# A change to a kernel

A Trainium2 kernel in raw Bass. Each change is traced through the code before it is run; then its result is given, and at the end why.

## The inputs

From the reference program:

~~~python
D_MODEL = 1024
BATCH = 1
SEQ = 512
DEPTH = 1
CHUNK = 64
Q_BLOCK = 128
N_MEM = 256
MIX_WIDTH = D_MODEL
FOX_WIDTH = MIX_WIDTH // 2
HGRN_WIDTH = MIX_WIDTH - FOX_WIDTH
FOX_HEAD_DIM = 64
FOX_HEADS = FOX_WIDTH // FOX_HEAD_DIM
HGRN_KEY_DIM = 128
HGRN_HEADS = HGRN_WIDTH // HGRN_KEY_DIM
HGRN_VAL_DIM = HGRN_WIDTH // HGRN_HEADS
X_HEADS = 4
X_HEAD_DIM = D_MODEL // X_HEADS
D_FF = 4 * D_MODEL
EPS = 1e-6
SPLITS = (FOX_WIDTH, FOX_WIDTH, FOX_WIDTH, FOX_HEADS, HGRN_WIDTH, HGRN_WIDTH, HGRN_WIDTH, HGRN_WIDTH)
IN_COLS = sum(SPLITS)
DEPTH_2 = 2
GRID_W = 64
POOL_WINDOWS = (2, 4, 8, 16)
N_POOL_GROUPS = 4
POOL_GROUP_DIM = D_MODEL // 8
POOL_DIM = N_POOL_GROUPS * POOL_GROUP_DIM
ATT_HEADS = 8
ATT_KV_HEADS = 2
ATT_HEAD_DIM = D_MODEL // 16
ATT_Q_DIM = ATT_HEADS * ATT_HEAD_DIM
ATT_KV_DIM = ATT_KV_HEADS * ATT_HEAD_DIM
ROPE_THETA = 10000.0
EVEN_IN_DIM = POOL_DIM + ATT_Q_DIM + 2 * ATT_KV_DIM
EVEN_MIX_DIM = POOL_DIM + ATT_Q_DIM
MLSTM_HEADS = 8
CONV_K = 5
def setup_inputs(seed=0):
    out = dict(first_inputs(seed))
    for name, value in second_inputs(seed + 1).items():
        if name != "x":
            out[name + "_2"] = value
    return out
def setup_inputs(seed=0):
    import zlib
    import numpy as np
    out = dict(_drawn_inputs(seed))
    spreads = {}
    factors = {'norm_mix_g': 3.332,
     'hgrn_lb_logits': 8.0,
     'hgrn_norm_g': 6.187,
     'norm_x_g': 8.0,
     'norm_mem_g': 8.0,
     'norm_ff_g': 2.985,
     'ev_b_pool_2': 6.106,
     'ev_q_gain_2': 8.0,
     'ev_k_gain_2': 8.0,
     'od_conv_b_2': 25.502}
    for name, (base, spread) in spreads.items():
        noise = np.random.default_rng([zlib.crc32(name.encode()), seed]).standard_normal(out[name].shape)
        drawn = base * np.exp(spread * noise) if base else spread * noise
        out[name] = __import__('jax').numpy.asarray(drawn.astype(out[name].dtype))
    for name, factor in factors.items():
        out[name] = (out[name] * factor).astype(out[name].dtype)
    return out
~~~

## The kernel

This version passes the check below. Parts that the changes do not touch are left out, as marked.

~~~python
from contextlib import ExitStack
import numpy as np
import concourse.bass as bass
from concourse import mybir
F32 = mybir.dt.float32
F32R = mybir.dt.float32r
BF16 = mybir.dt.bfloat16
U32 = mybir.dt.uint32
ALU = mybir.AluOpType
ACT = mybir.ActivationFunctionType
AX = mybir.AxisListType.X
P = 128
D = 1024
S = 512
KC = D // P
# ... lines 16 to 18 left out
UC = 256
# ... lines 20 to 27 left out
WINDOWS = (2, 4, 8, 16)
# ... lines 29 to 39 left out
    at = {}
    def stage(name):
        at[name] = (len(units), sum(u[5] for u in units))
# ... lines 43 to 148 left out
POOL_STEPS = sum(g + 2 for g in range(len(WINDOWS)))
# ... lines 150 to 155 left out
def halves(count):
    return 2 * count
# ... lines 158 to 162 left out
def bass_block_pair(nc, a, out):
    BASE = 16512
    top = [0]
    def place(name, shape, dt, offset=None):
        size = int(np.prod(shape[1:])) * (2 if dt == BF16 else 4)
        if offset is None:
            offset = top[0]
            top[0] += -(-size // 32) * 32
        return nc.alloc_sbuf_tensor_at(name, shape, dt, offset=BASE + offset), offset
# ... lines 172 to 177 left out
    uH, UHOFF = place("uH", [P, KC, S], F32R)
# ... lines 179 to 192 left out
    R, ROFF = [], []
# ... lines 194 to 204 left out
    AR = top[0]
# ... lines 206 to 249 left out
    ke = [place(f"ke{o}", [P, S], F32R, UHOFF + 2048 * o)[0] for o in range(4)]
# ... lines 251 to 258 left out
    gb = place("gb", [P, HG_H, S], F32, UHOFF + 8192)[0]
# ... lines 260 to 287 left out
    evq = place("evq", [P, 5, S], F32, AR + 8704)[0]
# ... lines 289 to 297 left out
    gqe = [place(f"gqe{o}", [P, S], F32R, UHOFF + 8192 + 2048 * o)[0] for o in range(4)]
    gqd = [place(f"gqd{o}", [P, S], F32R, ULOFF + 8192 + 2048 * o)[0] for o in range(4)]
# ... lines 300 to 302 left out
    gs = place("gs", [P, 5, S], F32, UHOFF)[0]
# ... lines 304 to 312 left out
    for i in range(4):
        offset = [ULOFF + 5120 * i] * TB
        for j in range(1, TB):
            offset[j] = offset[j - 1] + 512 * (TB - j + 1 if i % 2 == 0 else j)
        if i == 3:
# ... lines 318 to 323 stand in the diff
    lrow = place("lrow", [64, S], F32, ROFF[0])[0]
    Frow = place("Frow", [64, S], F32, ROFF[1])[0]
    Mrow = place("Mrow", [64, S], F32, SQOFF[0])[0]
# ... lines 327 to 336 left out
    with ExitStack() as ctx:
        ps = [ctx.enter_context(nc.psum_tensor(f"ps{i}", [P, S], F32)) for i in range(8)]
# ... lines 339 to 345 left out
        def sem(name):
            return ctx.enter_context(nc.semaphore(name))
        raw_in = [sem(f"raw_in{i}") for i in range(2)]
        w_hi, w_lo = sem("w_hi"), sem("w_lo")
# ... lines 350 to 359 left out
        gstep = sem("gstep")
# ... lines 361 to 377 left out
        relu_done, silu_done = sem("relu_done"), sem("silu_done")
        e_ms, e_root, e_inv = sem("e_ms"), sem("e_root"), sem("e_inv")
        e_bc, e_first, e_x = sem("e_bc"), sem("e_first"), sem("e_x")
# ... lines 381 to 387 stand in the diff
        gain_in, c_y, c_silu, o_sig = sem("gain_in"), sem("c_y"), sem("c_silu"), sem("o_sig")
        r_sel, r_ln, r_rows, r_em, r_tr, r_cols = (
            sem("r_sel"), sem("r_ln"), sem("r_rows"), sem("r_em"), sem("r_tr"), sem("r_cols"))
        mrow_out, bc_in = sem("mrow_out"), [sem(f"bc_in{i}") for i in range(BC_RING)]
        l_qk, l_w, l_a, l_wm, l_o, l_h = sem("l_qk"), sem("l_w"), sem("l_a"), sem("l_wm"), sem("l_o"), sem("l_h")
        n_sq, n_sum, n_rs, n_h, n_tr, n_g = (
            sem("n_sq"), sem("n_sum"), sem("n_rs"), sem("n_h"), sem("n_tr"), sem("n_g"))
# ... lines 395 to 404 left out
        def _(sp):
            def load(n, value=None, src=None):
                w, k0, kc, c0, c, _ = UNITS[n]
                if n >= 2:
                    sp.wait_ge(w_lo, halves((n if value is None else value) - 1))
                if src is None:
                    src = weight_view(w)[:, k0:k0 + kc, c0:c0 + c]
                sp.dma_start(raw[n % 2][:, 0:kc, 0:c], src).then_inc(raw_in[n % 2], 16)
# ... lines 413 to 527 left out
        def _(pool):
            def low(n, value=None):
                _, _, kc, _, c, _ = UNITS[n]
                pool.wait_ge(w_hi, (n if value is None else value) + 1)
                for k0, k1 in ((0, kc // 2), (kc // 2, kc)):
                    nc.gpsimd.tensor_tensor(wL[n % 2][:, k0:k1, 0:c], raw[n % 2][:, k0:k1, 0:c],
                                            wH[n % 2][:, k0:k1, 0:c].bitcast(F32), ALU.subtract).then_inc(w_lo, 1)
            def lows(first, last):
                for n in range(first, last):
                    low(n)
            def second_low(name, n):
                pool.wait_ge(inv_done, NORMS[name] + 1)
                low(n)
            def odd_lows(name, hi, lo, shifted=True):
                q0 = Q0[name + "_norm"]
                for j in ODD:
                    pool.wait_ge(op_hi, q0 + j + 1)
                    src = R[j // 2 % 2][:] if shifted else norm_tile(j)
                    nc.gpsimd.tensor_tensor(lo[:, j, :], src, hi[:, j, :].bitcast(F32), ALU.subtract).then_inc(odd_lo, 1)
            lows(0, AT["out"][0] + 1)
            for h in range(HG_H):
                for l, L in enumerate(HG_LEVELS):
# ... lines 550 to 557 left out
                    if h == 0 and l == 5:
                        low(AT["out"][0] + 1)
            lows(AT["out"][0] + 2, AT["xo"][0] + 1)
# ... lines 561 to 564 left out
            lows(AT["xo"][0] + 1, AT["ff1"][0])
            n0 = AT["ff1"][0]
            low(n0)
            second_low("ff1", n0 + 1)
            odd_lows("ff1", uH, uL, shifted=False)
            lows(n0 + 2, n0 + 8)
            with pool.Fori(1, 4) as i:
                for u in range(8):
                    low(n0 + u, i * 8 + (n0 + u))
            n = AT["ev_in"][0]
            low(n)
            pool.wait_ge(e_inv, 1)
            lows(n + 1, n + 3)
            for half in range(2):
                nc.gpsimd.memset(gvp[:, half, :, 0:64].bitcast(F32), 0.0)
                nc.gpsimd.memset(gvp[:, half, :, 128:192].bitcast(F32), 0.0)
                nc.gpsimd.memset(gvp[:, half, :, 256:320].bitcast(F32), 0.0).then_inc(g_pad, 1)
# ... lines 582 to 594 stand in the diff
            def inverse_sums(o):
                pool.wait_ge(g_inv, o + 1)
                if o:
# ... lines 598 to 603 left out
            for grp, w in enumerate(WINDOWS):
# ... lines 605 to 607 left out
                src, half = pu[:, grp, :], 1
                for lev in range(grp + 1):
                    n_out = S + 16 - 2 * half + 1
                    if g:
                        pool.wait_ge(gstep, g)
                    dst = pw[lev % 2]
                    nc.gpsimd.tensor_tensor(dst[:, 0:n_out], src[:, 0:n_out], src[:, half:half + n_out], ALU.add).then_inc(gstep, 1)
                    g += 1
                    src, half = dst[:], 2 * half
                off = 8 - w // 2
                pool.wait_ge(gstep, g)
                nc.gpsimd.tensor_tensor(pd[:, grp, :], src[:, off:off + S], icnt[:, grp, :], ALU.mult).then_inc(gstep, 1)
                g += 1
                pool.wait_ge(gstep, g)
                nc.gpsimd.tensor_tensor(pd[:, grp, :], pd[:, grp, :], pu[:, grp, 8:8 + S], ALU.subtract).then_inc(p_done, 1)
            inverse_sums(2)
            inverse_sums(3)
            def gated_ffn(layer):
                n0 = AT[f"ff2_{layer}"][0]
                low(n0)
                second_low(f"ff2_{layer}", n0 + 1)
                odd_lows(f"ff2_{layer}", uH, uL)
                lows(n0 + 2, n0 + 34)
            lows(AT["ev_out"][0] + 1, AT["ff2_0"][0])
            gated_ffn(0)
            n = AT["od_in"][0]
# ... lines 634 to 640 stand in the diff
                hv = slice(h * P, (h + 1) * P)
                pool.wait_ge(n_sq, h + 1)
                pool.wait_ge(gstep, POOL_STEPS + h + 1)
                nc.gpsimd.tensor_tensor(hs[:, :, hv], hs[:, :, hv], mo[:, :, hv], ALU.mult).then_inc(n_g, 1)
# ... lines 645 to 650 stand in the diff
                    nc.gpsimd.affine_select(out=diag, in_=diag, compare_op=ALU.is_ge, fill=0.0, base=0,
                                            pattern=[[sign, P]], channel_multiplier=-sign).then_inc(l_wm, 1)
                hv = slice(h * P, (h + 1) * P)
                nc.gpsimd.tensor_tensor(mo[:, :, hv], mo[:, :, hv],
                                        hgain[:, hv].rearrange("p (a c) -> p a c", a=1).to_broadcast([P, TB, P]),
                                        ALU.mult).then_inc(gstep, 1)
                if h in (0, 3, 5):
                    low(n + 11 + h // 2)
# ... lines 659 to 663 left out
            lows(AT["od_out"][0] + 1, AT["ff2_1"][0])
            gated_ffn(1)
        @block.scalar
        def _(act):
# ... lines 668 to 672 left out
            def high(n, i=None, du=0, db=0):
# ... lines 674 to 679 left out
                nc.scalar.activation(wH[n % 2][:, 0:kc, 0:c], raw[n % 2][:, 0:kc, 0:c], ACT.Copy).then_inc(w_hi, 1)
# ... lines 681 to 716 left out
            def high_op(q, dstH, src, wait, bias=None):
                act.wait_ge(*wait)
                if bias is None:
                    nc.scalar.activation(dstH, src, ACT.Copy).then_inc(op_hi, 1)
                else:
                    nc.scalar.activation(dstH, src, ACT.Identity, bias=bias).then_inc(op_hi, 1)
# ... lines 723 to 731 left out
            def shared_highs(name, unit, shift=None, to=hnH):
                odd0 = len(ODD) * SHARED.index(name)
                for j in range(KC):
                    tq[0] += 1
                    src, bias, ready = norm_tile(j), None if shift is None else shift(j), (op_t, tq[0])
                    if j in ODD and shift is not None:
# ... lines 738 to 740 left out
                        chain(nc.scalar.activation(R[j // 2 % 2][:], src, ACT.Identity, bias=bias))
                        src, bias, ready = R[j // 2 % 2][:], None, (op_t, tq[0])
                    high_op(Q0[name + "_norm"] + j, to[:, j, :], src, ready, bias)
                    if j == ODD[-1]:
                        high(unit)
            def attention(kind, beside={}):
# ... lines 747 to 750 left out
                for s in range(ns + 7 + late):
# ... lines 752 to 760 left out
                    if 0 <= t < ns:
# ... lines 762 to 766 left out
                        nc.scalar.activation(pT[h % 2][:, 0:nj, i * P:(i + 1) * P],
                                             ps[6 + (c["step0"] + t) % 2][:, 0:nj * P].rearrange("p (j t) -> p j t", j=nj),
                                             ACT.Copy).then_inc(pt_done, 1)
                    if s in beside:
                        beside[s]()
                    for o in outputs(kind, s - 5 - late):
                        act.wait_ge(pv_done, c["pv0"] + (o + 1 if kind == "cross" else 2 * o + 2))
                        nc.scalar.activation(uH[:, c["col0"] + o, :], ps[OUT_BANK[kind] + o % 2][:], ACT.Copy).then_inc(op_hi, 1)
            def cross_attention():
# ... lines 776 to 778 left out
                for s in range(ns + 8):
                    g = step0 + s
                    t = s - 3
                    if 0 <= t < ns:
# ... lines 783 to 786 left out
                        nc.scalar.activation(xpH[h % 2][:, :, i * P:(i + 1) * P],
                                             ps[6 + (step0 + t) % 2][:, 0:M_MEM].rearrange("p (j t) -> p j t", j=2),
                                             ACT.Copy).then_inc(pt_done, 1)
# ... lines 790 to 797 left out
                    if s >= 9 and s % 2 == 1:
                        o = (s - 9) // 2
                        act.wait_ge(pv_done, pv0 + o + 1)
                        nc.scalar.activation(uH[:, o, :], ps[CROSS_BANK[o % 2]][:], ACT.Copy).then_inc(op_hi, 1)
            def grid_attention(beside):
                step0 = ATT["grid"]["step0"]
                ns = GA_H * TB
                for s in range(ns + 10):
                    g = step0 + s
                    t = s - 3
                    if 0 <= t < ns:
# ... lines 809 to 812 left out
                        nc.scalar.activation(gpH[h % 2][:, :, i * P:(i + 1) * P],
                                             ps[6 + (step0 + t) % 2][:].rearrange("p (j t) -> p j t", j=TB),
                                             ACT.Copy).then_inc(pt_done, 1)
# ... lines 816 to 821 left out
                    if s - 1 in SUMS_STEP:
# ... lines 823 to 826 left out
                        nc.scalar.activation(gsc[:], ps[SUMS_BANK[o]][:], ACT.Copy).then_inc(g_sc, 1)
                    if s in beside:
                        beside[s]()
                    if s >= 16 and s % 8 == 0:
                        o = s // 8 - 2
                        act.wait_ge(g_out, o + 1)
                        nc.scalar.activation(uH[:, 4 + o, :], gout[:], ACT.Copy).then_inc(op_hi, 1)
# ... lines 834 to 836 left out
            def fox_attention():
                ns = FOX_H * TB
                for s in range(ns + 7):
                    t = s - 3
                    if 0 <= t < ns:
# ... lines 842 to 845 left out
                        nc.scalar.activation(probs(t // TB, t % TB), ps[6 + t % 2][:, 0:w].rearrange("p (b t) -> p b t", t=P),
                                             ACT.Copy).then_inc(pt_done, 1)
# ... lines 848 to 867 left out
                    if s == 29:
                        act.wait_ge(h_in, 16)
                        nc.scalar.activation(hsum[:], hraw[:], ACT.Copy).then_inc(h_cast, 1)
                    if s >= ns:
                        first_decays(s - ns)
                    for o in outputs("fox", s - 5):
                        act.wait_ge(pv_done, 2 * o + 2)
                        nc.scalar.activation(uH[:, o, :], ps[o % 2][:], ACT.Copy).then_inc(op_hi, 1)
            def decays_high(h):
# ... lines 877 to 879 left out
                nc.scalar.activation(lnH[h % 2][:], ps[4][:].rearrange("p (c d) -> p c d", c=TB), ACT.Copy).then_inc(h_lh, 1)
            def decay(h, g):
# ... lines 882 to 889 left out
                if g < 8:
                    to = dd[h % 2][:, 4 * (g // 4):4 * (g // 4) + 4, g % 4 * P:(g % 4 + 1) * P]
                    src = ps[4 + (g + 1) % 2][:].rearrange("p (l t) -> p l t", l=4)
                else:
                    if h:
                        act.wait_ge(h_kd, h)
                    to, src = ed[:], ps[5][:]
                nc.scalar.activation(to, src, ACT.Exp).then_inc(h_e, 1)
# ... lines 898 to 906 left out
            for name, r0, count in rows:
                src = a[name]
                nd = len(src.shape)
                flat = {1: "a -> a", 2: "a b -> (a b)", 3: "a b c -> (a b c)"}[nd]
                src = src if nd == 1 else src.rearrange(flat)
                act.dma_start(vrow[r0:r0 + count, :], src.rearrange("(r m) -> r m", m=P)).then_inc(vec_in, 16)
# ... lines 913 to 927 left out
            for x in (6, 7):
                act.wait_ge(x_tr, x + 1)
                nc.scalar.activation(xT[:, X_ORDER[x], :], ps[X_ORDER[x]][:], ACT.Copy).then_inc(x_last, 1)
# ... lines 931 to 936 left out
            def heads_high(x):
# ... lines 938 to 940 left out
                nc.scalar.activation((qd, kdd)[x // 4][o][64:128, :], ps[x % 4][64:128, :], ACT.Copy, scale=scale).then_inc(f_hi, 1)
# ... lines 942 to 954 left out
            for h in range(HG_H):
# ... lines 956 to 961 left out
                if h:
                    act.wait_ge(h_o, h)
                    nc.scalar.activation(ho[:, h - 1, :], ps[(h - 1) % 2][:], ACT.Copy).then_inc(h_os, 1)
# ... lines 965 to 967 left out
                nc.scalar.activation(kdT[:], ps[6][:, 0:384].rearrange("p (c d) -> p c d", c=3), ACT.Copy).then_inc(h_kts, 1)
# ... lines 969 to 973 left out
            nc.scalar.activation(ho[:, HG_H - 1, :], ps[(HG_H - 1) % 2][:], ACT.Copy).then_inc(h_os, 1)
# ... lines 975 to 1019 left out
            def first_unit():
# ... lines 1021 to 1024 left out
                for c in range(2):
                    act.wait_ge(relu_done, c + 1)
                    nc.scalar.activation(hnH[:, c, :], T[(q0 + c) % 2][:], ACT.Copy).then_inc(op_hi, 1)
            def squared_relu(i, last=False, first=0):
                for u in range(first, 8):
# ... lines 1030 to 1038 left out
                    if u < 4:
                        for c in range(2):
                            act.wait_ge(blk_taken, i * 16 + (t0 + 2 * u + c + 1))
                            nc.scalar.activation(hnH[:, 2 * u + c, :], T[(q0 + c) % 2][:], ACT.Copy).then_inc(op_hi, 1)
# ... lines 1043 to 1055 left out
            def head_norm_square(p):
# ... lines 1057 to 1061 left out
                nc.scalar.activation(gs[:, j, :], evq[:, j, :], ACT.Square).then_inc(g_sq, 1)
# ... lines 1063 to 1074 left out
            high(n + 4)
            head_norm_square(4)
            head_norm_roots((3, 4))
# ... lines 1078 to 1084 stand in the diff
                act.wait_ge(g_dup, j + 1)
                nc.scalar.activation(kdH[:, j, :], ps[DUP_BANK[j]][:], ACT.Copy).then_inc(g_kd, 1)
            high(n + 5)
# ... lines 1088 to 1098 left out
            def gated_ffn(layer):
# ... lines 1100 to 1103 left out
                def pair(p, i=None):
# ... lines 1105 to 1112 left out
                    for c in range(2):
                        act.wait_ge(blk_taken, add(taken, TAKEN[b + 2 + c + 1]))
                        nc.scalar.activation(hnH[:, 2 * p + c, :], T[(q0 + c) % 2][:], ACT.Copy).then_inc(op_hi, 1)
# ... lines 1116 to 1119 left out
                for c in range(2):
                    act.wait_ge(blk_taken, TAKEN[b0 + 2 + c + 1])
                    nc.scalar.activation(hnH[:, c, :], T[(q0 + c) % 2][:], ACT.Copy).then_inc(op_hi, 1)
# ... lines 1123 to 1144 left out
            def conv_silus(js):
                for j in js:
                    act.wait_ge(c_y, j + 1)
                    nc.scalar.activation(cy[:, j, :], cy[:, j, :], ACT.Silu).then_inc(c_silu, 1)
# ... lines 1149 to 1153 left out
            conv_silus(range(0, 2))
            high(n + 5)
            conv_silus(range(2, 3))
            high(n + 6)
            conv_silus(range(3, 4))
# ... lines 1159 to 1164 left out
            act.wait_ge(r_rows, 1)
            nc.scalar.activation(erow[:], erow[:], ACT.Exp, scale=-1.0).then_inc(r_em, 1)
# ... lines 1167 to 1175 stand in the diff
            nc.scalar.activation(ecol[:], ps[7][:, 0:256].rearrange("p (a b) -> p a b", a=TB), ACT.Copy).then_inc(r_cols, 1)
            act.wait_ge(r_cols, 2)
# ... lines 1178 to 1189 left out
                high_op(Q0["od_mix"] + j, uH[:, j, :], ps[MIX_BANK[j]][:], (n_tr, j + 1))
            nc.scalar.preload_act_table_set("natural_log_exp_and_others")
# ... lines 1192 to 1197 stand in the diff
                    for j in range(TB):
                        lo, hi = (j * P, S) if d == 0 else (0, (j + 1) * P)
# ... lines 1200 to 1224 left out
        def _(dve):
# ... lines 1226 to 1242 left out
            def residual_and_sums(b, name, gate=None, twice=False, raw=None, beside={}):
                def raw_low(j):
                    if raw is not None:
                        q0, dstH, dstL, scale = raw
                        dve.wait_ge(op_hi, q0 + j + 1)
                        nc.vector.scalar_tensor_tensor(out=dstL[:, j, :], in0=xT[:, j, :], scalar=scale(j),
                                                       in1=dstH[:, j, :].bitcast(F32), op0=ALU.mult, op1=ALU.subtract).then_inc(op_lo, 1)
# ... lines 1250 to 1280 left out
            def low_op(q, dstL, src, dstH, bias=None):
                dve.wait_ge(op_hi, q + 1)
                if bias is None:
                    nc.vector.tensor_tensor(dstL, src, dstH.bitcast(F32), ALU.subtract).then_inc(op_lo, 1)
                else:
                    nc.vector.scalar_tensor_tensor(out=dstL, in0=src, scalar=bias, in1=dstH.bitcast(F32),
                                                   op0=ALU.add, op1=ALU.subtract).then_inc(op_lo, 1)
            def normed_steps(name, gain, q0, shift=None, bank=4, to=(hnH, hnL)):
                dve.wait_ge(bc_done, NORMS[name] + 1)
                def low(j):
                    low_op(q0 + j, to[1][:, j, :], chunk_tile(q0 + j, q0), to[0][:, j, :], None if shift is None else shift(j))
                for j in range(KC):
# ... lines 1293 to 1297 left out
                    if j:
                        low(j - 1)
                    if j % 2:
                        yield
                low(KC - 1)
# ... lines 1303 to 1363 left out
            def cross_attention():
# ... lines 1365 to 1367 left out
                for s in range(ns + 9):
                    t = s - 4
                    if 0 <= t < ns:
                        h, i = t // TB, t % TB
                        ts = slice(i * P, (i + 1) * P)
# ... lines 1373 to 1375 left out
                        nc.vector.tensor_tensor(xpL[h % 2][:, :, ts], ps[6 + (step0 + t) % 2][:, 0:M_MEM].rearrange("p (j t) -> p j t", j=2),
                                                xpH[h % 2][:, :, ts].bitcast(F32), ALU.subtract).then_inc(x_pl, 1)
# ... lines 1378 to 1391 left out
            def grid_attention(beside):
                step0 = ATT["grid"]["step0"]
                ns = GA_H * TB
                for s in range(ns + 10):
                    t = s - 4
                    if 0 <= t < ns:
                        h, i = t // TB, t % TB
                        dve.wait_ge(pt_done, step0 + t + 1)
# ... lines 1400 to 1406 stand in the diff
                    if s < ns:
                        g = step0 + s
                        m = g % PR_RING
# ... lines 1410 to 1429 left out
            def fox_attention(beside):
                ns = FOX_H * TB
                for s in range(ns + 8):
                    if s < ns:
# ... lines 1434 to 1438 left out
                        chain(nc.vector.tensor_tensor_reduce(fpr[m][:, 0:w], ps[4 + s % 2][:, 0:w], fbc[h % 2][:, 0:w], 1.0, -3.0e38,
                                                             ALU.subtract, ALU.max, nmraw[:, m:m + 1]))
# ... lines 1441 to 1470 left out
            chain(nc.vector.tensor_tensor(lbt[:, 0:4], l0, lbt[:, 8:12], ALU.subtract))
            chain(nc.vector.tensor_tensor(lbt[:, 4:8], l1, lbt[:, 8:12], ALU.subtract))
# ... lines 1473 to 1483 left out
            for o in range(4):
                dve.wait_ge(f_hi, o + 1)
                for dst, half in ((qe[o][64:128, :], slice(0, 64)), (qd[o][0:64, :], slice(64, 128))):
                    high = (qe, qd)[half.start // 64][o][half, :]
                    ins = nc.vector.scalar_tensor_tensor(out=dst, in0=ps[o][half, :], scalar=FOX_D ** -0.5, in1=high.bitcast(F32),
                                                         op0=ALU.mult, op1=ALU.subtract)
                ins.then_inc(blk_taken, 1)
            for o in range(4):
# ... lines 1492 to 1494 left out
                for rows in (slice(0, 64), slice(64, 128)):
                    nc.vector.tensor_tensor(kle[o][rows, :], ps[o][0:64, :], ke[o][0:64, :].bitcast(F32), ALU.subtract)
                    ins = nc.vector.tensor_tensor(kld[o][rows, :], ps[o][64:128, :], kdd[o][64:128, :].bitcast(F32), ALU.subtract)
# ... lines 1498 to 1509 left out
            chain(nc.vector.tensor_tensor(frow[2][:], frow[2][:], frow[1][:], ALU.subtract))
# ... lines 1511 to 1531 left out
            def decays_low(h):
# ... lines 1533 to 1535 left out
                nc.vector.tensor_tensor(lnL[h % 2][:], ps[4][:].rearrange("p (c d) -> p c d", c=TB), lnH[h % 2][:].bitcast(F32),
                                        ALU.subtract).then_inc(h_ll, 1)
# ... lines 1538 to 1637 left out
            def take_split(bb, dst_h, dst_l, src):
                dve.wait_ge(blk_done, bb + 1)
                nc.vector.tensor_copy(dst_h, src).then_inc(x_hi, 1)
                his[0] += 1
                dve.wait_ge(x_hi, his[0])
                nc.vector.tensor_tensor(dst_l, src, dst_h.bitcast(F32), ALU.subtract).then_inc(blk_taken, 1)
# ... lines 1644 to 1656 left out
            for j in range(KC):
# ... lines 1658 to 1661 left out
                nc.vector.scalar_tensor_tensor(out=uL[:, j, :], in0=ps[(b + j) % 4][:], scalar=1.0 / 16, in1=uH[:, j, :].bitcast(F32),
                                               op0=ALU.mult, op1=ALU.subtract).then_inc(blk_taken, 1)
# ... lines 1664 to 1712 left out
            def plus_one(layer):
                done = (4, 7)[layer]
                dve.wait_ge(mod_done, done)
                half = slice(48 * layer, 48 * layer + 48)
                nc.vector.tensor_scalar(modp[:, half], mod[:, half], 1.0, None, ALU.add).then_inc(mod_done, 1)
                dve.wait_ge(mod_done, done + 1)
            def first_unit():
# ... lines 1720 to 1723 left out
                for c in range(2):
                    dve.wait_ge(op_hi, q0 + c + 1)
                    nc.vector.tensor_tensor(hnL[:, c, :], T[(q0 + c) % 2][:], hnH[:, c, :].bitcast(F32),
                                            ALU.subtract).then_inc(op_lo, 1)
            def hidden(u, i):
# ... lines 1729 to 1734 left out
                for c in range(2):
                    q = q0 + 2 * u + c
                    dve.wait_ge(op_hi, i * 8 + (q + 1))
                    nc.vector.tensor_tensor(hnL[:, 2 * u + c, :], T[q % 2][:], hnH[:, 2 * u + c, :].bitcast(F32),
                                            ALU.subtract).then_inc(op_lo, 1)
# ... lines 1740 to 1782 left out
            first = (evq[:, HEAD_ORDER[0], :], evf[:])
# ... lines 1784 to 1798 left out
            def take_head(b, p):
                take(b, evq[:, HEAD_ORDER[p], :], ps[b % 4][:])
            def head_gain(p):
# ... lines 1802 to 1804 left out
                nc.vector.scalar_tensor_tensor(out=evq[:, j, :], in0=evq[:, j, :], scalar=gain, in1=gs[:, j, :],
                                               op0=ALU.mult, op1=ALU.mult).then_inc(g_n, 1)
            def rotate(p):
# ... lines 1808 to 1810 left out
                chain(nc.vector.tensor_tensor(evq[:, j, :], evq[:, j, :], cosb[:], ALU.mult))
                nc.vector.tensor_tensor(evq[:, j, :], evq[:, j, :], T[p % 2][:], ALU.add).then_inc(g_roped, 1)
# ... lines 1813 to 1833 left out
            nc.vector.tensor_tensor(value_part(1), values_in, value_part(0).bitcast(F32), ALU.subtract).then_inc(v_row, 1)
            take_pool(0)
            rotate(1)
            rotate(2)
# ... lines 1838 to 1847 stand in the diff
            queries_low(0)
            take_pool(1)
            rotate(3)
# ... lines 1851 to 1863 left out
            def gated_ffn(layer):
# ... lines 1865 to 1867 left out
                def pair(p, i=None):
# ... lines 1869 to 1876 left out
                    for c in range(2):
                        q = q0 + 16 * last + 2 * p + c
                        dve.wait_ge(op_hi, add(chunks, q + 1))
                        nc.vector.tensor_tensor(hnL[:, 2 * p + c, :], T[(q0 + c) % 2][:], hnH[:, 2 * p + c, :].bitcast(F32),
                                                ALU.subtract).then_inc(op_lo, 1)
# ... lines 1882 to 1924 left out
            def convolution(j):
                for k in range(CONV_K):
                    tap = cols[:, V_CW + 8 * k + j:V_CW + 8 * k + j + 1]
                    src = cz[:, j, k:k + S]
                    if k == 0:
                        chain(nc.vector.tensor_scalar(cy[:, j, :], src, tap, cols[:, V_CB + j:V_CB + j + 1], ALU.mult, ALU.add))
                    else:
                        ins = nc.vector.scalar_tensor_tensor(out=cy[:, j, :], in0=src, scalar=tap, in1=cy[:, j, :],
# ... lines 1933 to 1953 left out
            def take_values(bb, u, half):
                dve.wait_ge(blk_done, bb + 1)
                for tb in range(2):
                    src = ps[bank(bb)][:, tb * UC:(tb + 1) * UC].rearrange("p (h v) -> p h v", h=2)
                    ins = nc.vector.tensor_copy(vx[:, 2 * half + tb, 2 * u:2 * u + 2, 0:ML_V], src)
# ... lines 1959 to 1985 left out
            def decayed(r):
                h, d, j = r // 8, r // 4 % 2, r % 4
                lo, hi = (j * P, S) if d == 0 else (0, (j + 1) * P)
                dve.wait_ge(l_wm, r + 1)
                dve.wait_ge(l_qk, 4 * h + j + 1)
# ... lines 1991 to 2016 left out
            def normed_head(h):
# ... lines 2018 to 2021 left out
                dve.wait_ge(n_g, h + 1)
# ... lines 2023 to 2067 left out
        def _(pe):
# ... lines 2069 to 2081 left out
            def unit_ready(n, units=None):
                pe.wait_ge(w_hi, add(units, n + 1))
                pe.wait_ge(w_lo, add(None if units is None else halves(units), halves(n) + 1))
            def unit_whole(n, units=None):
                pe.wait_ge(w_lo, add(None if units is None else halves(units), halves(n + 1)))
            def feature_unit(n, xh, xl, tokens=S, need=None, i=None, du=0, dt=0, ds=0, beside=None, between=None, whole=False, inside=None):
# ... lines 2088 to 2091 left out
                def chunk(c, k):
                    cs = slice(c * P, (c + 1) * P)
# ... lines 2094 to 2108 left out
                else:
                    for c in blocks:
                        bank_free(BLOCK0[n] + c, taken, silus)
                    for k in range(kc):
# ... lines 2113 to 2117 left out
                        for c in blocks:
                            cs = slice(c * P, (c + 1) * P)
# ... lines 2120 to 2123 left out
                        for c in blocks:
                            cs = slice(c * P, (c + 1) * P)
# ... lines 2126 to 2129 left out
            def token_block(n, b, tbs, xh, xl, c0=0, width=UC, whole=True):
                bank_free(b)
                for ks in (range(KC),) if whole else (range(KC // 2), range(KC // 2, KC)):
                    if ks[0]:
                        unit_whole(n)
                    for pos, tb in enumerate(tbs):
                        ts = slice(tb * P, (tb + 1) * P)
# ... lines 2137 to 2152 left out
            def broadcast(src, bank):
                for tb in range(TB):
                    ins = nc.tensor.transpose(ps[bank][:, tb * P:(tb + 1) * P], src[:, tb:tb + 1].to_broadcast([P, P]), ident)
# ... lines 2156 to 2166 left out
            def attention(kind):
# ... lines 2168 to 2171 left out
                def scores(g, h, i):
                    hp, blk, ts = (h % 2) * 64, h // 2, slice(i * P, (i + 1) * P)
# ... lines 2174 to 2178 left out
                        ins = nc.tensor.matmul(dst[:, 0:M_MEM], xq[:, 2 * h + 1, ts], xk[:, 2 * h + 1, :], start=False, stop=True)
                    else:
# ... lines 2181 to 2187 stand in the diff
                    ins.then_inc(sc_done, 1)
                def values(h, j=None):
                    hp = (h % 2) * 64
# ... lines 2191 to 2206 left out
                    ins = nc.tensor.matmul(ps[OUT_BANK["grid"] + h // 2 % 2][hp:hp + 64, :], evv[:, j, (h // 4) * 64:(h // 4) * 64 + 64],
# ... lines 2208 to 2229 left out
            def cross_attention():
# ... lines 2231 to 2234 left out
                def scores(s):
                    g, h, i = step0 + s, s // TB, s % TB
                    dst, ts = ps[CROSS_SCORES[s % 4]][:, 0:M_MEM], slice(i * P, (i + 1) * P)
# ... lines 2238 to 2257 left out
                def values(h, x):
# ... lines 2259 to 2266 left out
                    dst, cs = ps[CROSS_BANK[cc]][:], slice(h * UC + cc * P, h * UC + (cc + 1) * P)
# ... lines 2268 to 2272 left out
                def output_chunk(k):
# ... lines 2274 to 2280 left out
                    for cb in range(2):
                        b, cs = BLOCK0[n] + cb, slice(cb * P, (cb + 1) * P)
# ... lines 2283 to 2299 left out
            def grid_scores():
                step0, pv0, q0 = ATT["grid"]["step0"], ATT["grid"]["pv0"], Q0["ev_mix"]
                ns = GA_H * TB
                def scores(s):
# ... lines 2304 to 2307 left out
                        pe.wait_ge(g_roped, 4 if s == 2 else 5)
                    else:
                        pe.wait_ge(ex_done, g - (3 if s < 7 else 1))
# ... lines 2311 to 2317 stand in the diff
                return scores
            def grid_attention():
                step0, pv0, q0 = ATT["grid"]["step0"], ATT["grid"]["pv0"], Q0["ev_mix"]
# ... lines 2321 to 2409 left out
            def recurrence_units():
                for u in range(FOX_UNIT, AT["out"][0]):
                    unit_ready(u)
                    unit_whole(u)
                    for c in range(2):
                        b = BLOCK0[u] + c
                        bank_free(b)
                        for k in range(2 * KC if u >= FOX_UNIT + 6 else KC):
                            w = wH[u % 2], wL[u % 2]
                            if u >= FOX_UNIT + 6:
                                pos, k = k // KC, k % KC
                                ts = slice((2 * c + pos) * P, (2 * c + pos + 1) * P)
# ... lines 2422 to 2425 left out
                            else:
                                cs = slice(c * P, (c + 1) * P)
# ... lines 2428 to 2434 left out
            def fox_attention():
# ... lines 2436 to 2438 left out
                for s in range(ns + 4):
                    if s < ns:
                        h, i = s // TB, s % TB
                        o, ts, w = h // 2, slice(i * P, (i + 1) * P), (i + 1) * P
                        q, k, low = (qe, qd)[h % 2][o], (ke, kdd)[h % 2][o], (kle, kld)[h % 2][o]
# ... lines 2444 to 2459 left out
                    if 0 <= t < ns and t % TB == TB - 1:
                        h = t // TB
                        hp = (h % 2) * 64
# ... lines 2463 to 2696 left out
            def keys_twice():
                for j in range(2):
                    pe.wait_ge(g_roped, 2 + j)
                    nc.tensor.matmul(ps[DUP_BANK[j]][:], cst[:, C_DUP0 + j, :], evq[:, 4, :], start=True, stop=True).then_inc(g_dup, 1)
# ... lines 2701 to 2786 left out
            def values_beside():
                for u in range(10, 13):
                    unit_ready(n + u)
                    unit_whole(n + u)
                    for c in range(2):
                        b = BLOCK0[n + u] + c
                        bank_free(b)
                        for x in range(2 * KC):
                            pos, k = x // KC, x % KC
                            ts = slice((2 * c + pos) * P, (2 * c + pos + 1) * P)
# ... lines 2797 to 2802 left out
            def out_rows(h, d):
# ... lines 2804 to 2808 left out
                for i in range(TB):
                    dst = ps[6 + i // 2][:, (i % 2) * 129:(i % 2) * 129 + 129]
                    js = range(0, i + 1) if d == 0 else range(i, TB)
                    for j in js:
                        at = (i - j if d == 0 else i) * P
# ... lines 2814 to 2829 stand in the diff
                    pe.wait_ge(blk_taken, TAKEN[V_FILL[1]])
                elif j < 6:
                    pe.wait_ge(op_lo, Q0["od_mix"] + j - 1)
# ... lines 2833 to 2928 left out
~~~

## The check

Each version is built for the chip and then run in the instruction-level simulator with its race detector on. The run must end, and the outputs must be finite and agree with the reference within bounds. A version can fail by a data race, a semaphore race, a deadlock, NaN or inf, wrong values, a read of memory that it has not written, or a refusal by the build. The simulator fills memory that was never written with NaN and refuses most reads of bytes that still belong to an earlier tile.

## Change 1, to the kernel above

~~~diff
--- before.py
+++ after.py
@@ -318,6 +318,9 @@
             offset = [AR + 57088, ULOFF + 15360, AR + 55552, AR + 53504]
         wt.append([place(f"wt{i}{j}", [P, (TB - j if i % 2 == 0 else j + 1) * P], F32, offset[j])[0] for j in range(TB)])
     cy = place("cy", [P, KC, S], F32, UHOFF)[0]
+    QK_OFF = [[AR + 4096 * i + 2048 for i in range(4)], [UHOFF + 2048 * i for i in (0, 1, 4, 5)]]
+    mq = [[place(f"mq{x}{i}", [P, S], F32R, QK_OFF[x][i])[0] for i in range(2)] for x in range(2)]
+    mk = [[place(f"mk{x}{d}", [P, 2, UC], F32R, QK_OFF[x][2 + d])[0] for d in range(2)] for x in range(2)]
     hsq = T
     grow = place("grow", [P, S], F32, TOFF[0])[0]
     irow = place("irow", [64, S], F32, TOFF[1])[0]
@@ -381,7 +384,7 @@
         v_tr, v_row = sem("v_tr"), sem("v_row")
         ev_in, g_sq, g_sum, g_rs, g_n, g_rot, g_roped, g_dup, g_kd = (
             sem("ev_c_in"), sem("g_sq"), sem("g_sum"), sem("g_rs"), sem("g_n"), sem("g_rot"), sem("g_roped"), sem("g_dup"), sem("g_kd"))
-        g_qh, g_ql, g_kl, g_qe = sem("g_qh"), sem("g_ql"), sem("g_kl"), sem("g_qe")
+        qk_hi, qk_lo, g_kl, g_qe = sem("qk_hi"), sem("qk_lo"), sem("g_kl"), sem("g_qe")
         p_done, p_mm = sem("p_done"), sem("p_mm")
         g_pad, g_pl, g_inv, g_sx, g_bc, g_sc, g_out = (
             sem("g_pad"), sem("g_pl"), sem("g_inv"), sem("g_sx"), sem("g_bc"), sem("g_sc"), sem("g_out"))
@@ -582,13 +585,13 @@
             lows(n + 3, AT["ev_out"][0])
             pool.wait_ge(w_lo, halves(AT["ev_out"][0]))
             for o in range(1, 4):
-                pool.wait_ge(g_ql, o)
-                pool.wait_ge(g_qh, o + 1)
+                pool.wait_ge(qk_lo, o)
+                pool.wait_ge(qk_hi, o + 1)
                 nc.gpsimd.tensor_tensor(gqe[o][64:128, :], evq[0:64, o, :], gqe[o][0:64, :].bitcast(F32), ALU.subtract).then_inc(g_qe, 1)
                 pool.wait_ge(g_qe, o)
                 nc.gpsimd.tensor_tensor(gqd[o][0:64, :], evq[64:128, o, :], gqd[o][64:128, :].bitcast(F32),
-                                        ALU.subtract).then_inc(g_ql, 1)
-            pool.wait_ge(g_ql, 4)
+                                        ALU.subtract).then_inc(qk_lo, 1)
+            pool.wait_ge(qk_lo, 4)
             low(AT["ev_out"][0])
             pool.wait_ge(ev_in, 64)
             pool.wait_ge(mx_done, ATT["grid"]["step0"] + 10)
@@ -634,7 +637,27 @@
             low(n)
             second_low("od", n + 1)
             odd_lows("od", hnH, hnL)
-            lows(n + 2, n + 11)
+            lows(n + 2, n + 10)
+            def split_low(h, d):
+                own, other = slice(h % 2 * 64, h % 2 * 64 + 64), slice(64 - h % 2 * 64, 128 - h % 2 * 64)
+                done = 4 + 5 * h + (0, 3)[d]
+                if d == 0:
+                    q = mq[h // 4][h % 2]
+                    pool.wait_ge(qk_hi, 4 + 3 * h + 1)
+                    nc.gpsimd.tensor_tensor(q[other, :], cy[own, h // 2, :], q[own, :].bitcast(F32), ALU.subtract).then_inc(qk_lo, 1)
+                    done += 1
+                    pool.wait_ge(qk_lo, done)
+                k, src = mk[h // 4][d], cy[own, 4 + h // 2, d * UC:(d + 1) * UC]
+                pool.wait_ge(qk_hi, 4 + 3 * h + 2 + d)
+                nc.gpsimd.tensor_tensor(k[own, 1, :], src, k[own, 0, :].bitcast(F32), ALU.subtract).then_inc(qk_lo, 1)
+                pool.wait_ge(qk_lo, done + 1)
+                nc.gpsimd.tensor_tensor(k[other, 1, :], src, k[own, 0, :].bitcast(F32), ALU.subtract).then_inc(qk_lo, 1)
+                pool.wait_ge(qk_lo, done + 2)
+            pool.wait_ge(w_lo, halves(n + 10))
+            split_low(0, 0)
+            low(n + 10)
+            pool.wait_ge(w_lo, halves(n + 11))
+            split_low(0, 1)
             pool.wait_ge(gain_in, 16)
             pool.wait_ge(o_sig, 4)
             def gated_head(h):
@@ -645,6 +668,16 @@
             for h in range(ML_H):
                 for r in range(8 * h, 8 * h + 8):
                     d, j = r // 4 % 2, r % 4
+                    if h and j == 0:
+                        if d:
+                            pool.wait_ge(l_wm, r)
+                        else:
+                            pool.wait_ge(gstep, POOL_STEPS + h)
+                            if h - 1 in (0, 3, 5):
+                                pool.wait_ge(w_lo, halves(n + 12 + (h - 1) // 2))
+                            if h >= 3:
+                                pool.wait_ge(n_g, h - 2)
+                        split_low(h, d)
                     pool.wait_ge(l_w, r + 1)
                     diag = wt[r // 4 % 4][j][:, d * j * P:d * j * P + P]
                     sign = 1 if d == 0 else -1
@@ -1078,7 +1111,7 @@
             def queries_high(o):
                 act.wait_ge(g_roped, o + 2)
                 nc.scalar.activation(gqe[o][0:64, :], evq[0:64, o, :], ACT.Copy)
-                nc.scalar.activation(gqd[o][64:128, :], evq[64:128, o, :], ACT.Copy).then_inc(g_qh, 1)
+                nc.scalar.activation(gqd[o][64:128, :], evq[64:128, o, :], ACT.Copy).then_inc(qk_hi, 1)
             queries_high(0)
             queries_high(1)
             for j in range(2):
@@ -1167,9 +1200,26 @@
             output_gate(0)
             output_gate(1)
             high(n + 9)
+            def split_high(h, d):
+                own, other = slice(h % 2 * 64, h % 2 * 64 + 64), slice(64 - h % 2 * 64, 128 - h % 2 * 64)
+                if d == 0:
+                    if h >= 2:
+                        act.wait_ge(l_qk, 4 * (h - 1))
+                    if h == 4:
+                        act.wait_ge(qk_lo, 4 + 5 * h)
+                    nc.scalar.activation(mq[h // 4][h % 2][own, :], cy[own, h // 2, :], ACT.Copy).then_inc(qk_hi, 1)
+                if h:
+                    act.wait_ge(l_qk, 4 * (h - 1) + 2 * (d + 1))
+                k, src = mk[h // 4][d], cy[own, 4 + h // 2, d * UC:(d + 1) * UC]
+                nc.scalar.activation(k[own, 0, :], src, ACT.Copy)
+                nc.scalar.activation(k[other, 0, :], src, ACT.Copy).then_inc(qk_hi, 1)
             output_gate(2)
-            conv_silus(range(4, 8))
+            conv_silus(range(4, 6))
+            act.wait_ge(c_silu, 6)
+            split_high(0, 0)
+            conv_silus(range(6, 8))
             high(n + 10)
+            split_high(0, 1)
             output_gate(3)
             act.wait_ge(r_tr, 2)
             nc.scalar.activation(ccol[:], ps[6][:, 0:256].rearrange("p (a b) -> p a b", a=TB), ACT.Copy).then_inc(r_cols, 1)
@@ -1192,6 +1242,8 @@
             for h in range(ML_H):
                 for d in range(2):
                     s = 2 * h + d
+                    if h:
+                        split_high(h, d)
                     act.wait_ge(bc_in[s % BC_RING], 16 * (s // BC_RING + 1))
                     if s >= 4:
                         act.wait_ge(l_o, s - 3)
@@ -1400,7 +1452,7 @@
                         if i == 0 and h >= 2:
                             dve.wait_ge(pv_done, ATT["grid"]["pv0"] + h - 1)
                         if t == TB:
-                            dve.wait_ge(g_ql, 4)
+                            dve.wait_ge(qk_lo, 4)
                         ts = slice(i * P, (i + 1) * P)
                         nc.vector.tensor_tensor(gpL[h % 2][:, :, ts], ps[6 + (step0 + t) % 2][:].rearrange("p (j t) -> p j t", j=TB),
                                                 gpH[h % 2][:, :, ts].bitcast(F32), ALU.subtract).then_inc(g_pl, 1)
@@ -1838,10 +1890,10 @@
             head_gain(3)
             head_gain(4)
             def queries_low(o):
-                dve.wait_ge(g_qh, o + 1)
+                dve.wait_ge(qk_hi, o + 1)
                 nc.vector.tensor_tensor(gqe[o][64:128, :], evq[0:64, o, :], gqe[o][0:64, :].bitcast(F32), ALU.subtract)
                 nc.vector.tensor_tensor(gqd[o][0:64, :], evq[64:128, o, :], gqd[o][64:128, :].bitcast(F32),
-                                        ALU.subtract).then_inc(g_ql, 1)
+                                        ALU.subtract).then_inc(qk_lo, 1)
             def keys_low(j):
                 dve.wait_ge(g_kd, j + 1)
                 nc.vector.tensor_tensor(kdL[:, j, :], ps[DUP_BANK[j]][:], kdH[:, j, :].bitcast(F32), ALU.subtract).then_inc(g_kl, 1)
@@ -2181,7 +2233,7 @@
                         if i == 0 and h % 4 == 0:
                             pe.wait_ge(g_kl, h // 4 + 1)
                         if i == 0 and h % 2 == 0:
-                            pe.wait_ge(g_ql, blk + 1)
+                            pe.wait_ge(qk_lo, blk + 1)
                         q = (gqe, gqd)[h % 2][blk]
                         nc.tensor.matmul(dst[:], q[:, ts], kdH[:, h // 4, :], start=True, stop=False)
                         ins = nc.tensor.matmul(dst[:], q[:, ts], kdL[:, h // 4, :], start=False, stop=True)
@@ -2311,7 +2363,7 @@
                     if i == 0 and h % 4 == 0:
                         pe.wait_ge(g_kl, h // 4 + 1)
                     if i == 0 and h % 2 == 0:
-                        pe.wait_ge(g_ql, h // 2 + 1)
+                        pe.wait_ge(qk_lo, h // 2 + 1)
                     q, ts = (gqe, gqd)[h % 2][h // 2], slice(i * P, (i + 1) * P)
                     nc.tensor.matmul(ps[grid_bank(s)][:], q[:, ts], kdH[:, h // 4, :], start=True, stop=False)
                     nc.tensor.matmul(ps[grid_bank(s)][:], q[:, ts], kdL[:, h // 4, :], start=False, stop=True).then_inc(sc_done, 1)
@@ -2814,16 +2866,17 @@
                         ins = nc.tensor.matmul(dst, wt[(2 * h + d) % 4][j][:, at:at + P], vx[:, j, h, :],
                                                start=(j == js[0]), stop=(j == js[-1]))
                 ins.then_inc(l_o, 1)
-            pe.wait_ge(c_silu, KC)
             def scores_half(h, d):
                 if h >= ML_H:
                     return
-                hp = (h % 2) * 64
-                for j in range(2 * d, 2 * d + 2):
+                q, k = mq[h // 4][h % 2], mk[h // 4][d]
+                pe.wait_ge(qk_lo, 4 + 5 * h + (3, 5)[d])
+                for x in range(2):
+                    j = 2 * d + x
                     if h:
                         pe.wait_ge(l_a, 8 * (h - 1) + 4 + j + 1)
-                    nc.tensor.matmul(ps[j][:], cy[hp:hp + 64, 4 + h // 2, j * P:(j + 1) * P], cy[hp:hp + 64, h // 2, :],
-                                     start=True, stop=True).then_inc(l_qk, 1)
+                    nc.tensor.matmul(ps[j][:], k[:, 0, x * P:(x + 1) * P], q[:], start=True, stop=False)
+                    nc.tensor.matmul(ps[j][:], k[:, 1, x * P:(x + 1) * P], q[:], start=False, stop=True).then_inc(l_qk, 1)
             def head_transposes(j):
                 pe.wait_ge(n_h, j + 1)
                 if j < 2:
~~~

### Trace

1. The hunks, in order:
   - Placement adds `mq` and `mk`, eight 2048-byte F32R tiles. Set 0 is in the `AR` arena and set 1 is over `cy` chunks 0, 1, 4, 5.
   - `g_qh`/`g_ql` become `qk_hi`/`qk_lo`. The grid waits in Pool, DVE and PE are renamed, and so is the increment in ACT.
   - Pool moves `low(n + 10)`, adds `split_low`, and calls it for head 0 before the loop and for later heads inside it.
   - ACT adds `split_high`, splits the last `conv_silus`, and calls `split_high(h, d)` in the exponent loop.
   - PE drops `wait_ge(c_silu, KC)`. `scores_half` now issues two F32R matmuls per bank `ps[j]`.

2. Does the renamed pair start the new phase at 4? `queries_high(o)` gives `qk_hi` one per o, and the `+ 4` offsets need four. On `qk_lo`, DVE `queries_low(0)` gives 1 and Pool o=1..3 gives 3, after waiting for `qk_lo >= o`. Pool then waits for 4. All grid waits are at most 4 and the new waits exceed 4, so later increments cannot meet an old wait early. The DVE and Pool increments remain chained.

3. Count the heads. ACT gives `qk_hi` 3 per head. For head 0: q makes 5, k half 0 makes 6, k half 1 makes 7. Pool waits for 5, 6, 7. For head 3 it waits for 14, 15, 16; for head 7, 26, 27, 28. Pool gives `qk_lo` 3 for d=0 and 2 for d=1. Head 0 reaches 7 and 9; PE waits for `4+0+(3,5)`, which is 7 and 9. Head 3 reaches 22 and 24; head 7 reaches 42 and 44. PE matches each. Only Pool increments `qk_lo` here, and it waits after each step, so no semaphore race follows.

4. Is the arithmetic the same? For h even, `own` is 0:64. `q` holds qh in `own` and ql in `other`. `k[:,0]` holds kh in both halves; `k[:,1]` holds kl in both. The two K=128 matmuls give kh·qh + kh·ql + kl·qh + kl·ql. The column is `d*UC + x*P`, which equals `j*P` for j=2d+x. Heads 1, 3 and so on swap halves consistently in q and k. `start=True` then `start=False` targets one bank with 512 columns. Values agree up to the split precision.

5. Operands: both matmul inputs are F32R and written as F32R. Pool reads only SBUF, both inputs start in the same quadrant, and its output starts 64 partitions away, as the `gqe` lines do. Each dependent Pool op has a `qk_lo` or `qk_hi` wait in front. The first `k[own, 0]` activation carries no increment, but the next one on ACT does. The Trainium skill states strict FIFO for the ACT queue.

6. Who writes `cy` before the first read? ACT waits for `c_silu >= 6` before `split_high(0, 0)`, covering chunks 0..5; heads 0 to 3 need chunks 0, 1, 4, 5. Heads 4 to 7 need 2, 3, 6, 7. Chunks 6 and 7 are silued before `high(n + 10)`, and ACT later waits for `r_cols >= 2`, whose ACT increment follows them in FIFO order. Pool reads only after `qk_hi` from later ACT work. The removed PE wait covered reads of `cy` that PE no longer makes.

7. Are tiles overwritten too early? `mq[x][h%2]` returns at h+2: ACT waits for `l_qk >= 4(h-1)`, so scores of head h-2 are complete. For h=2 that is 4, for h=7 it is 24. `mk[x][d]` returns at h+1 after `l_qk >= 4(h-1)+2(d+1)`: h=1, d=0 needs 2, and h=7, d=1 needs 28. Pool's own reads precede the PE reads through `qk_lo`.

8. The move to set 1 at h=4: `mq[1]` and `mk[1]` lie on `cy` chunks 0, 1, 4, 5. ACT waits for `qk_lo >= 24`, which Pool reaches only after `split_low(3, 1)`, the last reader. ACT's own reads precede those Pool steps.

9. Set 0 is at AR+2048, +6144, +10240, +14336, each 2048 bytes. What else lives there? The placements of `hs`, `mo` and `cz` are left out. A [P, 4, 1024] F32 tile at `AR` would have pitch 4096, with heads 4..7 in exactly these halves; set 0 serves heads 0..3 only, so that layout fits. A `cz` there would also be consistent: `c_y` 6 precedes the first write, up to AR+12288, and `c_y` 8 precedes the write at AR+14336. This is a consistency, not a proof.

10. Does `uH` as the mix operand collide with set 1? ACT writes `uH[:, j, :]` after `n_tr >= j+1`. If j=0 were written before `split_high(6, 0)`, the query of head 6 would destroy it. The call site is left out. `wt` fills ULOFF..ULOFF+16384, `wt[0]` is live until head 6 and `wt[3]` until head 7, which suggests that the mix operands are taken late if their low part is `uL`. PE transposes issued after head 7's scores would then order the overwrite. The printed lines do not finish this question.

11. Pool order at loop joins. At h=1 it waits for `gstep` POOL_STEPS+1 and `w_lo` halves(n+12), covering `low(n + 11)` at h=0. At h=4, halves(n+13) matches `low(n + 12)` at h=3; at h=6, halves(n+14) matches `low(n + 13)`. `n_g >= h-2` needs `gated_head(h-3)` issued earlier; its call is left out, and a lag of two heads meets it. Before the loop, halves(n+10) follows lows through n+9, and halves(n+11) follows `low(n + 10)`.

12. Is there a cycle? Pool `split_low(0, 0)` needs `qk_hi` 6, which ACT issues before `high(n + 10)`; `low(n + 10)` comes after both. In the loop, `split_high(h, d)` needs scores of h-1, which need `l_a` of h-2 and Pool's split of h-1, all fed by earlier ACT work. At h=4 the wait for 24 needs `l_wm` 28, fed by exponents of head 3, d=0, already issued. PE waiting for `split_low(h+1, 0)` needs Pool to finish head h's masks, which need exponents of head h only. No cycle appears in the printed lines.

13. Counts, reuse waits and arithmetic close. The riskiest new access is the write of set 1 over `cy` at head 4, closed by `act.wait_ge(qk_lo, 4 + 5 * h)`. Its later overlap with the mixed operand in `uH` remains the main unclosed risk, ahead of the unseen `AR` neighbours. The forecast is a pass.

Verdict before the run: it passes the check (chance of passing: 70 in 100).

### Result

The version passed the check. It also gave the right result on a Trainium2 chip.

## Why change 1 passed

A near version failed with a data race:

~~~text
RaceCondition: Serialization hazard (Pool instruction with Q7 core 4 writing SBUF partitions 64-79 then Pool instruction with Q7 core 0 writing SBUF partitions 64-79): the earlier instruction is Pool instruction #336 and engine Pool is only synchronized with Pool instructions through #332 when the current instruction issues; two Q7 cores both reading, or both writing, the same 16 SBUF partitions at the same time can corrupt data and hang the Pool engine (seen on trn2 hardware). Make the Pool engine wait for the earlier instruction's completion before it issues the current one.
Earlier instruction:
[cut]
~~~

From that version to this one (the hunks that bear on the fault; 2 others are left out):

~~~diff
--- before.py
+++ after.py
@@ -641,14 +641,21 @@
             def split_low(h, d):
                 own, other = slice(h % 2 * 64, h % 2 * 64 + 64), slice(64 - h % 2 * 64, 128 - h % 2 * 64)
+                done = 4 + 5 * h + (0, 3)[d]
                 if d == 0:
                     q = mq[h // 4][h % 2]
                     pool.wait_ge(qk_hi, 4 + 3 * h + 1)
                     nc.gpsimd.tensor_tensor(q[other, :], cy[own, h // 2, :], q[own, :].bitcast(F32), ALU.subtract).then_inc(qk_lo, 1)
+                    done += 1
+                    pool.wait_ge(qk_lo, done)
                 k, src = mk[h // 4][d], cy[own, 4 + h // 2, d * UC:(d + 1) * UC]
                 pool.wait_ge(qk_hi, 4 + 3 * h + 2 + d)
-                nc.gpsimd.tensor_tensor(k[own, 1, :], src, k[own, 0, :].bitcast(F32), ALU.subtract)
+                nc.gpsimd.tensor_tensor(k[own, 1, :], src, k[own, 0, :].bitcast(F32), ALU.subtract).then_inc(qk_lo, 1)
+                pool.wait_ge(qk_lo, done + 1)
                 nc.gpsimd.tensor_tensor(k[other, 1, :], src, k[own, 0, :].bitcast(F32), ALU.subtract).then_inc(qk_lo, 1)
+                pool.wait_ge(qk_lo, done + 2)
+            pool.wait_ge(w_lo, halves(n + 10))
             split_low(0, 0)
             low(n + 10)
+            pool.wait_ge(w_lo, halves(n + 11))
             split_low(0, 1)
             pool.wait_ge(gain_in, 16)
@@ -663,4 +670,12 @@
                     d, j = r // 4 % 2, r % 4
                     if h and j == 0:
+                        if d:
+                            pool.wait_ge(l_wm, r)
+                        else:
+                            pool.wait_ge(gstep, POOL_STEPS + h)
+                            if h - 1 in (0, 3, 5):
+                                pool.wait_ge(w_lo, halves(n + 12 + (h - 1) // 2))
+                            if h >= 3:
+                                pool.wait_ge(n_g, h - 2)
                         split_low(h, d)
                     pool.wait_ge(l_w, r + 1)
~~~

The easiest break was between Pool instructions. In a Pool compute instruction the Q7 cores count from the operand's start partition. A 128-partition write such as `low` has core 4 on partitions 64-79. `q[other, :]` for head 0 starts at 64, so core 0 writes them. `low(n + 9)` followed by `split_low(0, 0)` fits the message exactly. That pair is likely; the message does not name it.

`pool.wait_ge(w_lo, halves(n + 10))` now completes that `low` first, and `halves(n + 11)` does the same before `split_low(0, 1)`. In the loop, `l_wm`, `gstep`, `w_lo` and `n_g` waits finish the masks, gain, weight and gate work. Inside, `pool.wait_ge(qk_lo, done + 2)` finishes the split before the next full-width instruction. The added increment makes five per head, and ACT and PE count `5 * h`.

The rule comes from the message: two cores may not both read or both write the same 16 partitions at once. The GPSIMD page adds that consecutive Pool instructions are no barrier between cores. For the data itself, `act.wait_ge(qk_lo, 4 + 5 * h)` at head 4 holds the write over `cy` until Pool's `split_low(3, 1)` is complete. Removing that wait alone: not run.

The trace in hindsight. The forecast was right. The counts of steps 3, 7, 8 and 11 decided it, and they recount correctly, for example 22 and 24 for head 3. Step 5 is false in "its output starts 64 partitions away": for `k[own, 1, :]` the output starts at the inputs' own partition, a distance of 0. The trace never asked which Q7 core serves which partitions. Step 11 lists some of the waits that matter but treats them as counts, and step 13 names the `cy` overwrite as the riskiest new access. Steps 9 and 10 rest on left-out placements and call sites, and step 11 on the left-out `gated_head` call. The pass settles their doubts for the simulated run, and the chip gave the right result.

To carry over. When Pool instructions on a 64-partition operand starting at 64 are put among 128-partition ones, check that Pool waits for the earlier instruction's completion at each change of start partition, because the Q7 core serving a given partition changes.
